# A change to a kernel

A Trainium2 kernel in Tile for eight cores. Each change is traced through the code before it is run; then its result is given, and at the end why.

## The inputs

From the reference program:

~~~python
D_MODEL = 1024
BATCH = 1
SEQ = 512
DEPTH = 1
PLE_DIM = 256
ATTN_WIDTH = D_MODEL // 2
CONV_WIDTH = D_MODEL - ATTN_WIDTH
ATTN_HEAD_DIM = 64
N_ATTN_HEADS = ATTN_WIDTH // (2 * ATTN_HEAD_DIM)
ATTN_V_DIM = 2 * ATTN_HEAD_DIM
QK_COLS = N_ATTN_HEADS * 2 * ATTN_HEAD_DIM
V_COLS = N_ATTN_HEADS * ATTN_V_DIM
IN_COLS = 2 * QK_COLS + V_COLS + 2 * CONV_WIDTH
CONV_KERNEL = 31
ROPE_THETA = 10000.0
Q_BLOCK = 128
N_PEER_HEADS = 8
N_KEYS = 128
N_EXPERTS = N_KEYS * N_KEYS
PEER_TOPK = 16
PEER_QUERY_DIM = 256
PEER_HALF = PEER_QUERY_DIM // 2
PEER_CHUNK = 128
EPS = 1e-6
kernel_name = "hymba_conv_diffattn_peer_ple"
_drawn_inputs = setup_float32
def setup_float32(seed: int = 0) -> dict:
    key = jax.random.key(0)
    ks = jax.random.split(key, 24)
    f32 = jnp.float32
    nrm = lambda k, shape, s: jax.random.normal(k, shape, f32) * s
    gain = lambda k, shape: 1.0 + 0.02 * jax.random.normal(k, shape, f32)
    L, D = DEPTH, D_MODEL
    return {
        "x": nrm(ks[0], (BATCH, SEQ, D), 1.0),
        "p": nrm(ks[1], (DEPTH, BATCH, SEQ, PLE_DIM), 1.0),
        "attn_norm_g": gain(ks[2], (L, D)),
        "w_in": nrm(ks[3], (L, D, IN_COLS), D ** -0.5),
        "lambda_q1": nrm(ks[4], (L, ATTN_HEAD_DIM), 0.1),
        "lambda_k1": nrm(ks[5], (L, ATTN_HEAD_DIM), 0.1),
        "lambda_q2": nrm(ks[6], (L, ATTN_HEAD_DIM), 0.1),
        "lambda_k2": nrm(ks[7], (L, ATTN_HEAD_DIM), 0.1),
        "subln_g": gain(ks[8], (L, ATTN_V_DIM)),
        "conv_w": nrm(ks[9], (L, CONV_KERNEL, CONV_WIDTH), CONV_KERNEL ** -0.5),
        "conv_b": nrm(ks[10], (L, CONV_WIDTH), 0.02),
        "conv_ln_g": gain(ks[11], (L, CONV_WIDTH)),
        "conv_ln_b": nrm(ks[12], (L, CONV_WIDTH), 0.02),
        "w_out": nrm(ks[13], (L, D, D), D ** -0.5),
        "ffn_norm_g": gain(ks[14], (L, D)),
        "peer_wq": nrm(ks[15], (L, D, N_PEER_HEADS * PEER_QUERY_DIM), D ** -0.5),
        "peer_keys": nrm(ks[16], (L, 2, N_KEYS, PEER_HALF), PEER_HALF ** -0.5),
        "peer_u": nrm(ks[17], (L, N_EXPERTS, D), D ** -0.5),
        "peer_v": nrm(ks[18], (L, N_EXPERTS, D), N_PEER_HEADS ** -0.5),
        "ple_norm_g": gain(ks[19], (L, D)),
        "ple_w_gate": nrm(ks[20], (L, D, D), D ** -0.5),
        "ple_w_proj": nrm(ks[21], (L, PLE_DIM, D), PLE_DIM ** -0.5),
        "final_norm_g": gain(ks[22], (D,)),
    }
def setup_float32(seed=0):
    import zlib
    import numpy as np
    out = dict(_drawn_inputs(seed))
    spreads = {}
    factors = {'subln_g': 8.811,
     'conv_ln_g': 10.033,
     'conv_ln_b': 19.228,
     'ffn_norm_g': 7.935,
     'ple_norm_g': 200.0,
     'final_norm_g': 22.378}
    for name, (base, spread) in spreads.items():
        noise = np.random.default_rng([zlib.crc32(name.encode()), seed]).standard_normal(out[name].shape)
        drawn = base * np.exp(spread * noise) if base else spread * noise
        out[name] = __import__('jax').numpy.asarray(drawn.astype(out[name].dtype))
    for name, factor in factors.items():
        out[name] = (out[name] * factor).astype(out[name].dtype)
    return out
def setup_inputs():
    return {k: jnp.asarray(v).astype(jnp.bfloat16) for k, v in setup_float32(0).items()}
~~~

## The kernel

This version passes the check below. Parts that the changes do not touch are left out, as marked.

~~~python
import numpy as np
import ml_dtypes
import concourse.bass as bass
from concourse import mybir
AL = mybir.AluOpType
AF = mybir.ActivationFunctionType
BF = mybir.dt.bfloat16
F32 = mybir.dt.float32
U32 = mybir.dt.uint32
AX = mybir.AxisListType
RG = [list(range(8))]
EIGHT = ("core_a", "core_b", "hbm")
EPS = 1e-6
# ... lines 14 to 22 left out
def _tables():
# ... lines 24 to 30 left out
    perm = np.zeros((128, 128), np.float32)
# ... lines 32 to 37 left out
    ident = np.eye(128, dtype=np.float32)
    id2 = np.concatenate([np.eye(64), np.eye(64)], axis=0)
    iot = np.tile(np.arange(128, dtype=np.float32)[None], (128, 1))
    ir = np.tile(np.repeat(np.arange(16, dtype=np.float32), 16)[None], (128, 1))
    cb = np.concatenate([ident, perm, sel.reshape(128, 64), id2, iot, ir], axis=1).astype(bf)
    pair = np.zeros((128, 128), np.float32)
# ... lines 44 to 54 left out
    sc = np.zeros((2, 128, 2), np.float32)
# ... lines 56 to 58 left out
    mk = np.zeros((2, 128, 2, 512), np.float32)
    q = np.arange(128)[:, None]
    k = np.arange(256)[None]
    for s in range(2):
        for b in range(2):
            mk[s, :, b, :256] = np.where(k <= q + 128 * b, 0.0, BIG)
            mk[s, :, b, 256:] = 0.0 if s else BIG
    return cs, cb, cf, cu, sc, mk.astype(bf)
CAND = [(0, 1, 16), (1, 1, 8), (2, 2, 5), (4, 4, 3), (8, 8, 1)]
NC = sum(a * b for _, a, b in CAND)
def kernel(tc, ins, outs):
    nc = tc.nc
    V, S, P, T, Y = nc.vector, nc.scalar, nc.gpsimd, nc.tensor, nc.sync
    ET = mybir.EngineType
    cs_n, cb_n, cf_n, cu_n, sc_n, mk_n = _tables()
    cs_d = nc.inline_tensor(cs_n, "t_cs")
    cb_d = nc.inline_tensor(cb_n, "t_cb")
# ... lines 76 to 78 left out
    mk_d = nc.inline_tensor(mk_n, "t_mk")
    def after(ins_, other):
        tc.add_manual_dep(ins_.ins, other.ins.name,
# ... lines 82 to 84 left out
    def bulk(out, in_, hold=None):
        d = Y.dma_start(out=out, in_=in_)
# ... lines 87 to 91 left out
    def exch(dst, src, pattern, gather=False, **sizes):
        with tc.collective(replica_groups=RG, shared_outs=[dst], sems=1) as cc:
            kw = dict(repeat=pattern) if gather else dict(rearrange=pattern)
            inc = cc.remote_dma_broadcast_einops(dst, src, remote_sem=cc.sems[0], sizes=sizes or None, **kw)
            cc.wait_inc(cc.sems[0], inc, acquire=[dst])
    with tc.sbuf_pool(name="const", bufs=1) as cp, \
# ... lines 98 to 100 left out
        def pmm(name="mm", shape=(128, 512), dt=F32):
            return ps.tile(list(shape), dt, name=name, tag="mm", bufs=3)
        def ptp(shape, dt=BF):
            return ps.tile(list(shape), dt, name="tp", tag="tp", bufs=1)
        def put(shape, dt=BF):
            return ps.tile(list(shape), dt, name="ut", tag="ut", bufs=2)
        def psm(shape, dt=F32, name="sm"):
            return ps.tile(list(shape), dt, name=name, tag="acc", bufs=2)
# ... lines 109 to 111 left out
        kyT = cp.tile([128, 2, 128], BF, name="kyT")
        h1 = bp.tile([128, 2, 256], F32, name="h1")
        oT = bp.tile([128, 8, 32], BF, name="oT")
        yR = bp.tile([64, 8, 2, 32], BF, name="yR")
        mTs = bp.tile([128, 8, 64], BF, name="mTs")
        mT = bp.tile([128, 8, 8, 64], BF, name="mT")
        xo = bp.tile([128, 2, 256], BF, name="xo")
        iotE = bp.tile([128, 128, 16], BF, name="iotE")
        cb = cp.tile([128, 768], BF, name="cb")
        cf = cp.tile([128, 256], F32, name="cf")
        cu = cp.tile([128, 512 + 2 * NC], U32, name="cu")
        ident, perm, sel = cb[:, 0:128], cb[:, 128:256], cb[:, 256:320].rearrange("p (j t) -> p j t", j=2)
        id2, iot, ir = cb[:, 320:384], cb[:, 384:512], cb[:, 512:768].rearrange("p (r k) -> p r k", r=16)
        pair, identf = cf[:, 0:128], cf[:, 128:256]
# ... lines 126 to 132 stand in the diff
        slg = cp.tile([128, 128], BF, name="slg")
        fing = cp.tile([128, 256], BF, name="fing")
        lam = cp.tile([128, 2], F32, name="lam")
        nlam = cp.tile([128, 1], F32, name="nlam")
# ... lines 137 to 144 stand in the diff
            rs = cp.tile(list(ms.shape), F32, name="rs" + nm)
            P.tensor_tensor(rs[:], ms, mhalf[: ms.shape[0], : ms.shape[1]], AL.pow)
            return rs
        def rstd_from(ss, scale, nm):
            ms = cp.tile([ss.shape[0], ss.shape[1]], F32, name="ms" + nm)
            V.tensor_scalar(ms[:], ss, scale, EPS, AL.mult, AL.add)
            return pw(ms[:], nm)
        uv = ins["peer_u"][0].rearrange("(a p) f -> p a f", p=128)
        ur = [None] * 16
# ... lines 154 to 157 left out
        def ugrp(n, eng):
            for _ in range(n):
                a, hf = divmod(ucount[0], 2)
                ucount[0] += 1
                pu = put([128, 4, 128])
                for k in range(4):
                    kk = hf * 4 + k
                    T.transpose(pu[:, k], ur[a][:, kk * 128:(kk + 1) * 128], ident)
                dst = UT[:, hf * 4:hf * 4 + 4, a * 128:(a + 1) * 128]
                if eng == "S" or (eng == "B" and hf):
                    S.copy(dst, pu[:])
                else:
                    V.tensor_copy(dst, pu[:])
        with tc.sbuf_pool(name="pa", bufs=1) as pa:
            xs = pa.tile([128, 4, 1024], BF, name="xs")
            W = pa.tile([128, 8, 512], BF, name="W")
# ... lines 174 to 187 stand in the diff
            for b in range(4):
                off = s_ * 256 + b * 128 if b < 2 else (1 - s_) * 256 + (b - 2) * 128
                Y.dma_start(out=xs[:, b], in_=xv[bass.ds(off, 128), :])
# ... lines 191 to 204 stand in the diff
                Y.dma_start(out=lamv[:, i], in_=ins[n][0:1, :].to_broadcast([128, 64]))
            Y.dma_start(out=slg[:], in_=ins["subln_g"][0:1, :].to_broadcast([128, 128]))
            Y.dma_start(out=cf[:], in_=cf_d[:, :])
            x2 = xv.rearrange("(b t) d -> t b d", b=2)
            for dq in range(4):
                Y.dma_start(out=xo[dq * 32:dq * 32 + 32], in_=x2[bass.ds(pid * 32, 32), :, dq * 256:dq * 256 + 256])
            for a in range(6):
                load_u(a)
            wov = ins["w_out"][0].rearrange("(k p) c -> p k c", p=128)
            for k in range(0, 8, 2):
                bulk(wo[:, k:k + 2], wov[:, k:k + 2])
            kyr = pa.tile([128, 2, 128], BF, name="kyr")
            bulk(kyr[:], ins["peer_keys"][0].rearrange("c n d -> n c d"))
            bulk(wq[:], ins["peer_wq"][0].rearrange("(k p) c -> p k c", p=128))
            bulk(cu[:], cu_d[:, :])
            for a in range(6, 12):
                load_u(a)
            ss = pa.tile([128, 8], F32, name="ss")
            msx = pa.tile([128, 4], F32, name="msx")
            rsx = pa.tile([128, 4], F32, name="rsx")
# ... lines 225 to 244 stand in the diff
                        pts[b // 2, hk] = put([128, 4, 256]) if b < 2 else pmm("pt", (128, 4, 256), BF)
                    for k in range(4):
                        kk = hk * 4 + k
                        T.transpose(pts[b // 2, hk][:, k, (b % 2) * 128:(b % 2) * 128 + 128], xs[:, b, kk * 128:(kk + 1) * 128], ident)
            def evac_x(hb):
                for kk in range(8):
                    dst, src = aT[:, kk, hb * 256:hb * 256 + 256], pts[hb, kk // 4][:, kk % 4]
                    if kk % 2:
# ... lines 253 to 350 stand in the diff
                V.scalar_tensor_tensor(lj[:], lamv[:, 2 * i], 1.0, lamv[:, 2 * i + 1], AL.mult, AL.mult, accum_out=lam[:, i:i + 1])
            S.activation(lam[:], lam[:], AF.Exp)
            V.scalar_tensor_tensor(nlam[:], lam[:, 1:2], -0.2, lam[:, 0:1], AL.add, AL.subtract)
            V.tensor_scalar(slg[:], slg[:], 0.8, None, AL.mult)
            on = pa.tile([128, 2, 128], BF, name="on")
            rz = pa.tile([128, 4], F32, name="rz")
            def combine(b):
                V.reciprocal(rz[:, 2 * b:2 * b + 2], zz[:, 2 * b:2 * b + 2])
                V.tensor_tensor(rz[:, 2 * b + 1:2 * b + 2], rz[:, 2 * b + 1:2 * b + 2], nlam[:], AL.mult)
                p1 = pa.tile([128, 512], BF, name="p1", bufs=2)
                V.tensor_scalar(p1[:], pes[2 * b + 1][:], rz[:, 2 * b + 1:2 * b + 2], None, AL.mult)
                pc = pa.tile([128, 512], BF, name="pc", bufs=2)
                V.scalar_tensor_tensor(pc[:], pes[2 * b][:], rz[:, 2 * b:2 * b + 1], p1[:], AL.mult, AL.add)
                return pc
            def tr_p(pc):
                pT = ptp([128, 4, 128])
                for kb in range(4):
                    T.transpose(pT[:, kb], pc[:, kb * 128:(kb + 1) * 128], ident)
                pcT = pa.tile([128, 4, 128], BF, name="pcT", bufs=2)
                return pT, pcT
            def pv_mm(b, pcT):
                pO = pmm("pO", (128, 128))
                for kb in range(4):
                    T.matmul(pO[:], pcT[:, kb], vt[:, kb], start=kb == 0, stop=kb == 3)
                so = pa.tile([128, 1], F32, name="so", bufs=2)
                S.activation(junk[:, :128], pO[:], AF.Square, accum_out=so[:])
                return pO, so
            def sub_norm(b, pO, so):
# ... lines 379 to 434 stand in the diff
                for k in range(8):
                    lt = oTv[:, k] if k < 4 else yc[:, k - 4]
                    for dq in range(4):
                        T.matmul(ph[dq * 32:dq * 32 + 32, b], lt[:, b * 32:b * 32 + 32], wo[:, k, dq * 256:dq * 256 + 256],
                                 start=k == 0, stop=k == 7, tile_position=(0, dq * 32))
            sh = pa.tile([128, 2], F32, name="sh")
            hn = pa.tile([128, 2, 256], BF, name="hn")
            for b in range(2):
                V.tensor_tensor(h1[:, b], ph[:, b], xo[:, b], AL.add)
                S.activation(junk[:, b * 256:b * 256 + 256], h1[:, b], AF.Square, accum_out=sh[:, b:b + 1])
            pss = psm([128, 2])
            T.matmul(pss[:], pair, sh[:], start=True, stop=True)
            rh = rstd_from(pss[:], 1.0 / 1024, "h")
            pht = ptp([128, 2, 2, 128])
            for b in range(2):
                V.tensor_scalar(hn[:, b], h1[:, b], rh[:, b:b + 1], None, AL.mult)
                for c in range(2):
                    T.transpose(pht[:, b, c], hn[:, b, c * 128:(c + 1) * 128], ident)
                V.tensor_tensor(mTs[:, :, b * 32:b * 32 + 32].rearrange("p (q c) t -> p c q t", c=2),
# ... lines 454 to 460 stand in the diff
            po = pb.tile([64, 256], BF, name="po")
            mv = mT[:].rearrange("p r k (j i) -> p k j r i", j=4)
            qT = pb.tile([128, 2, 512], BF, name="qT", tag="yr", bufs=2)
            first = None
            for c in range(2):
                pq = pmm("pq")
                for k in range(8):
                    m_ = T.matmul(pq[:].rearrange("p (j r i) -> p j r i", j=4, r=8), wq[:, k, c * 128:(c + 1) * 128], mv[:, k], start=k == 0, stop=k == 7)
                    first = first or m_
                for hb in range(2):
                    sl = slice(hb * 256, hb * 256 + 256)
                    if c:
                        S.copy(qT[:, c, sl], pq[:, sl])
# ... lines 474 to 478 left out
            vv = ins["peer_v"][0].rearrange("(a p) f -> p a f", p=128)
            for b in range(2):
                Y.dma_start(out=po[b * 32:b * 32 + 32], in_=ins["p"][0, 0][bass.ds(pid * 32 + b * 256, 32), :])
            bulk(wp[:], ins["ple_w_proj"][0].rearrange("(k p) c -> p k c", p=128))
# ... lines 483 to 486 left out
            wgv = ins["ple_w_gate"][0].rearrange("(k p) c -> p k c", p=128)
            for k in range(0, 8, 2):
                bulk(wg[:, k:k + 2], wgv[:, k:k + 2])
            fg = ins["final_norm_g"].rearrange("(o d) -> o d", o=1)
            for dq in range(4):
                Y.dma_start(out=fing[dq * 32:dq * 32 + 32], in_=fg[:, dq * 256:dq * 256 + 256].to_broadcast([32, 256]))
            psc = []
            for b in range(2):
                pscore = pmm("psc", (128, 2, 2, 128))
                for q in range(2):
                    for c in range(2):
                        T.matmul(pscore[:, q, c], qT[:, c, (b * 2 + q) * 128:(b * 2 + q + 1) * 128], kyT[:, c], start=True, stop=True)
                psc.append(pscore)
            sps = []
            for b in range(2):
                sp = pb.tile([128, 2, 2, 128], F32, name="sp", tag="ysd", bufs=2)
                V.scalar_tensor_tensor(sp[:].rearrange("p a c n -> p (a c n)").bitcast(U32), psc[b][:].rearrange("p a c n -> p (a c n)").bitcast(U32),
# ... lines 504 to 506 left out
            def a_tile(e):
                pA = pmm("pA")
                for k in range(8):
                    T.matmul(pA[:].rearrange("p (j r i) -> p j r i", j=4, r=8), UT[:, k, e * 128:(e + 1) * 128], mv[:, k], start=k == 0, stop=k == 7)
                S.activation(gA[:, e], pA[:], AF.Gelu)
            def topk(b):
# ... lines 513 to 526 left out
                for i0, ni, nj in CAND:
                    V.tensor_tensor(cd[:, :, o:o + ni * nj].rearrange("p q (i j) -> p q i j", i=ni),
                                    sv[:, :, 0, i0:i0 + ni, None].to_broadcast([128, 2, ni, nj]),
                                    sv[:, :, 1, None, 0:nj].to_broadcast([128, 2, ni, nj]), AL.add)
# ... lines 531 to 533 left out
                V.scalar_tensor_tensor(cd[:].rearrange("p q n -> p (q n)").bitcast(U32), cd[:].rearrange("p q n -> p (q n)").bitcast(U32),
                                       0xFFFFFF00, cu[:, 512:512 + 2 * NC], AL.bitwise_and, AL.bitwise_or)
                ct = pb.tile([128, 2, 16], F32, name="ct", bufs=2)
                for rnd in range(2):
                    for q in range(2):
                        V.max(ct[:, q, rnd * 8:rnd * 8 + 8], cd[:, q])
                    if rnd == 0:
                        for q in range(2):
                            V.match_replace(cd[:, q], ct[:, q, 0:8], cd[:, q], -3.0e38)
                gd = pb.tile([128, 2, 16], F32, name="gd", bufs=2)
                V.tensor_tensor(gd[:], ct[:], ct[:, :, 0:1].to_broadcast([128, 2, 16]), AL.subtract)
                ge = pb.tile([128, 2, 16], F32, name="ge", bufs=2)
                S.activation(ge[:], gd[:], AF.Exp)
                iu = pb.tile([128, 2, 2, 16], U32, name="iu", bufs=2)
                V.tensor_scalar(iu[:, :, 0], ct[:].bitcast(U32), 4, 15, AL.logical_shift_right, AL.bitwise_and)
                V.tensor_scalar(iu[:, :, 1], ct[:].bitcast(U32), 15, None, AL.bitwise_and)
# ... lines 550 to 552 left out
                V.tensor_tensor(oh[:], ir[:, None, :, :].to_broadcast([128, 4, 16, 16]), iff[:, :, None, :].to_broadcast([128, 4, 16, 16]), AL.is_equal)
                V.tensor_tensor(oh[:], oh[:], ef[:].rearrange("p q c r -> p (q c) r")[:, :, :, None].to_broadcast([128, 4, 16, 16]), AL.mult)
                val = pb.tile([128, 2, 3, 16], BF, name="val", bufs=2)
                with nc.allow_low_precision(reason="integers below 128 are exact in bf16"):
                    V.tensor_reduce(val[:, :, 0:2], oh[:].rearrange("p (q c) r k -> p q c k r", q=2), AX.X, AL.add)
                gz = pb.tile([128, 2], F32, name="gz", bufs=2)
                V.tensor_reduce(gz[:], ge[:], AX.X, AL.add)
                V.reciprocal(gz[:], gz[:])
                V.tensor_tensor(val[:, :, 2], ge[:], gz[:, :, None].to_broadcast([128, 2, 16]), AL.mult)
                return val
            def send_ix(val):
                pvl = ptp([48, 2, 128])
                for q in range(2):
                    T.transpose(pvl[:, q], val[:, q].rearrange("p v k -> p (v k)"), ident)
# ... lines 567 to 569 left out
                exch(ix[:], vs[:].rearrange("p s q i -> p s (q i)"), "R (v k) S t -> S (R k) v t", v=3, R=8)
                return ix
            def onehots(ix, u):
                oh1 = pb.tile([128, 128, 16], BF, name="oh1", tag="oh1", bufs=2)
                oh2 = pb.tile([128, 128, 16], BF, name="oh2", bufs=2)
                ts_ = slice(u * 16, u * 16 + 16)
                V.tensor_tensor(oh1[:], iotE[:], ix[:, 0:1, ts_].to_broadcast([128, 128, 16]), AL.is_equal)
                V.tensor_tensor(oh2[:], iotE[:], ix[:, 1:2, ts_].to_broadcast([128, 128, 16]), AL.is_equal)
                V.tensor_tensor(oh2[:], oh2[:], ix[:, 2:3, ts_].to_broadcast([128, 128, 16]), AL.mult)
                return oh1, oh2
            def g_mm(Gs, u, oh1, oh2):
                for t0 in range(0, 16, 4):
                    pg = put([128, 4, 128], F32)
                    for t in range(4):
                        T.matmul(pg[:, t], oh2[:, :, t0 + t], oh1[:, :, t0 + t], start=True, stop=True)
                    S.copy(Gs[:, :, u * 16 + t0:u * 16 + t0 + 4].rearrange("p e t -> p t e"), pg[:])
            Gr = []
            def send_g(Gs):
# ... lines 588 to 620 stand in the diff
                T.transpose(ppt[:, k], po[:, k * 128:(k + 1) * 128], ident[0:64, 0:64])
            pT2 = pb.tile([128, 2, 64], BF, name="pT2")
            S.copy(pT2[:], ppt[:])
            pe_ = pmm("pe_", (128, 2, 256))
            for b in range(2):
                for k in range(2):
                    for dq in range(4):
                        T.matmul(pe_[dq * 32:dq * 32 + 32, b], pT2[:, k, b * 32:b * 32 + 32], wp[:, k, dq * 256:dq * 256 + 256],
                                 start=k == 0, stop=k == 1, tile_position=(0, dq * 32))
            eh = pb.tile([128, 2, 256], F32, name="eh")
            S.mul(eh[:], pe_[:], 0.5)
            def make_h(j):
                b, q = divmod(j, 2)
                H = pb.tile([128, 16, 8, 16], BF, name="H", bufs=2)
                for e0 in range(0, 16, 4):
                    V.tensor_tensor(H[:, e0:e0 + 4], gA[:, e0:e0 + 4, j * 128:(j + 1) * 128].rearrange("p e (r i) -> p e r i", r=8),
                                    Gr[b][:, :, e0:e0 + 4, q * 16:(q + 1) * 16].rearrange("p r e i -> p e r i"), AL.mult)
                return H
            ysd, yrr, accs = {}, {}, {}
            def y_mm(j, dh, H, e0=0, e1=16):
                if dh == 0 and e0 == 0:
                    ysd[j] = pb.tile([128, 1024], BF, name="ysd", tag="ysd", bufs=2)
                if e0 == 0:
                    ysd[j, dh] = pmm("pY")
                pY = ysd[j, dh]
                for e in range(e0, e1):
                    T.matmul(pY[:], H[:, e].rearrange("p r i -> p (r i)"), VV[e][:, dh * 512:dh * 512 + 512], start=e == 0, stop=e == 15)
                if e1 == 16:
                    if dh:
                        V.tensor_copy(ysd[j][:, 512:1024], pY[:])
                    else:
                        S.copy(ysd[j][:, 0:512], pY[:])
            def send_y(j):
                yr = pb.tile([128, 1024], BF, name="yr", tag="yr", bufs=2)
                exch(yr[:], ysd[j][:], "R (S i) d -> S (R i) d", S=8, R=8)
                yrr[j] = yr
            def reduce_y(j):
                b, q = divmod(j, 2)
                if q == 0:
                    accs[b] = psm((128, 256), name="acc")
                for dq in range(4):
                    T.matmul(accs[b][dq * 32:dq * 32 + 32, :], sel[:, q], yrr[j][:, dq * 256:dq * 256 + 256],
                             start=q == 0, stop=q == 1, tile_position=(0, dq * 32))
            fb = {}
            def fin0(b):
                h2 = pb.tile([128, 256], F32, name="h2", bufs=2)
                V.tensor_tensor(h2[:], accs[b][:], h1[:, b], AL.add)
                jk = pb.tile([128, 256], BF, name="jk", bufs=2)
                s1 = pb.tile([128, 1], F32, name="s1", bufs=2)
                S.activation(jk[:], h2[:], AF.Square, accum_out=s1[:])
# ... lines 671 to 701 stand in the diff
                s3 = pb.tile([128, 1], F32, name="s3", bufs=2)
                S.activation(jk[:], h3[:], AF.Square, accum_out=s3[:])
                fb[b] = (h3, s3)
            def fin4(b):
                h3, s3 = fb[b]
                pn = psm((128, 1), name="pn")
                T.matmul(pn[:], pair, s3[:], start=True, stop=True)
                r3 = rstd_from(pn[:], 1.0 / 1024, "f%d" % b)
                of = pb.tile([128, 256], BF, name="of", bufs=2)
                V.scalar_tensor_tensor(of[:], h3[:], r3[:], fing[:], AL.mult, AL.mult)
                og = pb.tile([128, 8, 256], BF, name="og", tag="oh1", bufs=2)
                exch(og[:], of[:], "R p d -> S p R d", gather=True)
                for dq in range(4):
                    Y.dma_start(out=outs[0][0][b * 256:(b + 1) * 256, dq * 256:dq * 256 + 256].rearrange("(r i) d -> i r d", r=8),
                                in_=og[dq * 32:dq * 32 + 32])
            H0 = make_h(0)
            od = onehots(ix1, 1)
# ... lines 719 to 728 left out
            reduce_y(0)
            H2 = make_h(2)
            y_mm(1, 1, H1)
            send_y(1)
            y_mm(2, 0, H2, 0, 12)
            reduce_y(1)
            fin0(0)
            H3 = make_h(3)
# ... lines 737 to 743 stand in the diff
            send_y(2)
            y_mm(3, 0, H3, 0, 8)
            fin4(0)
            y_mm(3, 0, H3, 8, 16)
            reduce_y(2)
            y_mm(3, 1, H3)
            send_y(3)
# ... lines 751 to 756 stand in the diff
~~~

## The check

Each version is built for the chip and then run in the instruction-level simulator with its race detector on. The run must end, and the outputs must be finite and agree with the reference within bounds. A version can fail by a data race, a semaphore race, a deadlock, NaN or inf, wrong values, a read of memory that it has not written, or a refusal by the build. The simulator fills memory that was never written with NaN and refuses most reads of bytes that still belong to an earlier tile. Tile gives a tile its slot at its first write; tiles of one tag take their slots in the order in which the code first writes them, while other ready work may be reordered; a deadlock over slots is found when the kernel is built. The race detector takes semaphore waits and drains, with what follows from them, as order. Queue order serves between TensorE's matmuls and transposes, except in the row-tile case below; on another engine it does not order a compute instruction's write after an earlier compute instruction's read, whatever the distance. It also counts as data races, when nothing orders them, two engines on one PSUM bank and 32-partition quadrant, reads included; two matmuls from different row tiles of one tiling mode into one bank and quadrant; and two Pool instructions in which different Q7 cores both read or both write the same 16 partitions, the cores being counted from each operand's start partition. A wait on an engine's compute instruction covers its earlier compute instructions. Most reads of SBUF or PSUM bytes last written under another tensor's name are refused, padding included.

## Change 1, to the kernel above

~~~diff
--- before.py
+++ after.py
@@ -126,7 +126,10 @@
         ones = cp.tile([128, 128], F32, name="ones")
         onesb = cp.tile([128, 1], BF, name="onesb")
         mhalf = cp.tile([128, 4], F32, name="mhalf")
-        vrow = cp.tile([48, 128], BF, name="vrow")
+        vrow = cp.tile([8, 128], BF, name="vrow")
+        vrow2 = cp.tile([48, 128], BF, name="vrow2")
+        junk0 = cp.tile([128, 4], F32, name="junk0")
+        epst = cp.tile([128, 1], F32, name="epst")
         gT = cp.tile([128, 48], F32, name="gT")
         lnT = gT[:, 40:48]
         lamv = cp.tile([128, 4, 64], BF, name="lamv")
@@ -137,8 +140,9 @@
         sc = cp.tile([128, 2], F32, name="sc")
         cbb = cp.tile([128, 1], BF, name="cbb")
         cbf = cp.tile([128, 1], F32, name="cbf")
-        V.memset(vrow[:].bitcast(U32), 0)
         V.memset(mhalf[:], -0.5)
+        V.memset(epst[:], EPS)
+        V.memset(vrow2[:].bitcast(U32), 0)
         V.memset(ones[:], 1.0)
         V.memset(onesb[:], 1.0)
         def pw(ms, nm):
@@ -174,14 +178,12 @@
             cst = pa.tile([128, 2, 512], F32, name="cst")
             mk = pa.tile([128, 2, 512], BF, name="mk")
             xv = ins["x"][0]
+            warm = psm((128, 256), name="warm")
+            for i in range(18):
+                T.matmul(warm[:], cb[:, 0:128], cb[:, 0:256], start=True, stop=True)
             S.dma_start(out=cb[:, 0:256], in_=cb_d[:, 0:256])
             S.dma_start(out=vrow[0:8], in_=ins["attn_norm_g"][0].rearrange("(k p) -> k p", p=128))
-            S.dma_start(out=vrow[8:16], in_=ins["ffn_norm_g"][0].rearrange("(k p) -> k p", p=128))
-            S.dma_start(out=vrow[16:24], in_=ins["ple_norm_g"][0].rearrange("(k p) -> k p", p=128))
-            S.dma_start(out=vrow[24:39], in_=ins["conv_w"][0].rearrange("k c -> (k c)")[0:1920].rearrange("(k p) -> k p", p=128))
-            S.dma_start(out=vrow[39:40, 0:64], in_=ins["conv_w"][0, 30:31, :])
-            S.dma_start(out=vrow[40:44], in_=ins["conv_ln_g"][0].rearrange("(k p) -> k p", p=128))
-            S.dma_start(out=vrow[44:48], in_=ins["conv_ln_b"][0].rearrange("(k p) -> k p", p=128))
+            S.activation(junk0[:], mhalf[:], AF.Square)
             pid = Y.partition_id()
             s_ = pid % 2
             h_ = pid // 2
@@ -191,14 +193,20 @@
             wv = ins["w_in"][0].rearrange("(k p) c -> p k c", p=128)
             Y.dma_start(out=W[:, :, 128:256], in_=wv[:, :, bass.ds(h_ * 128 + 512, 128)])
             Y.dma_start(out=W[:, :, 0:128], in_=wv[:, :, bass.ds(h_ * 128, 128)])
+            Y.dma_start(out=cst[:, :, 0:256], in_=cs_d[:, :, bass.ds(s_ * 256, 256)])
+            Y.dma_start(out=cst[:, :, 256:512], in_=cs_d[:, :, bass.ds((1 - s_) * 256, 256)])
             Y.dma_start(out=W[:, :, 448:512], in_=wv[:, :, bass.ds(pid * 64 + 2048, 64)])
             Y.dma_start(out=W[:, :, 384:448], in_=wv[:, :, bass.ds(pid * 64 + 1536, 64)])
-            Y.dma_start(out=cst[:, :, 0:256], in_=cs_d[:, :, bass.ds(s_ * 256, 256)])
-            Y.dma_start(out=cst[:, :, 256:512], in_=cs_d[:, :, bass.ds((1 - s_) * 256, 256)])
+            Y.dma_start(out=vrow2[8:16], in_=ins["ffn_norm_g"][0].rearrange("(k p) -> k p", p=128))
+            Y.dma_start(out=vrow2[16:24], in_=ins["ple_norm_g"][0].rearrange("(k p) -> k p", p=128))
+            Y.dma_start(out=vrow2[24:39], in_=ins["conv_w"][0].rearrange("k c -> (k c)")[0:1920].rearrange("(k p) -> k p", p=128))
+            Y.dma_start(out=vrow2[39:40, 0:64], in_=ins["conv_w"][0, 30:31, :])
+            Y.dma_start(out=vrow2[40:44], in_=ins["conv_ln_g"][0].rearrange("(k p) -> k p", p=128))
+            Y.dma_start(out=vrow2[44:48], in_=ins["conv_ln_b"][0].rearrange("(k p) -> k p", p=128))
+            Y.dma_start(out=cb[:, 256:768], in_=cb_d[:, 256:768])
+            Y.dma_start(out=mk[:], in_=mk_d[bass.ds(s_, 1), :, :, :].rearrange("o p b k -> (o p) b k"))
             Y.dma_start(out=W[:, :, 256:384], in_=wv[:, :, bass.ds(h_ * 128 + 1024, 128)])
-            Y.dma_start(out=cb[:, 256:768], in_=cb_d[:, 256:768])
             Y.dma_start(out=sc[:], in_=sc_d[bass.ds(s_, 1), :, :].rearrange("o p b -> (o p) b"))
-            Y.dma_start(out=mk[:], in_=mk_d[bass.ds(s_, 1), :, :, :].rearrange("o p b k -> (o p) b k"))
             Y.dma_start(out=cbb[0:64], in_=ins["conv_b"][0].rearrange("(c o) -> c o", o=1))
             Y.dma_start(out=cbb[64:128], in_=ins["conv_b"][0].rearrange("(c o) -> c o", o=1))
             for i, n in enumerate(["lambda_q1", "lambda_k1", "lambda_q2", "lambda_k2"]):
@@ -225,20 +233,14 @@
             junk = pa.tile([128, 1024], BF, name="junk")
             junk2 = pa.tile([128, 1024], BF, name="junk2")
             aT = pa.tile([128, 8, 512], BF, name="aT")
-            S.activation(junk[:], xs[:, 0], AF.Square, scale=0.03125, accum_out=ss[:, 0:1])
-            V.scalar_tensor_tensor(junk2[:], xs[:, 1], 1.0 / 1024, xs[:, 1], AL.mult, AL.mult, accum_out=ss[:, 1:2])
-            S.activation(junk[:], xs[:, 2], AF.Square, scale=0.03125, accum_out=ss[:, 2:3])
-            pv_ = ptp([128, 48])
-            T.transpose(pv_[:], vrow[:], ident[0:48, 0:48])
+            pts = {}
             def finish_norm(b, two=False):
+                P.tensor_tensor(msx[:, b:b + 1], ss[:, b:b + 1], epst[:], AL.add)
                 if two:
-                    V.scalar_tensor_tensor(msx[:, b:b + 1], ss[:, b:b + 1], EPS, ss[:, b + 1:b + 2], AL.add, AL.add)
-                else:
-                    V.tensor_scalar(msx[:, b:b + 1], ss[:, b:b + 1], EPS, None, AL.add)
+                    P.tensor_tensor(msx[:, b:b + 1], msx[:, b:b + 1], ss[:, b + 1:b + 2], AL.add)
                 P.tensor_tensor(rsx[:, b:b + 1], msx[:, b:b + 1], mhalf[:, 0:1], AL.pow)
             def scale_x(b):
                 V.tensor_scalar(xs[:, b], xs[:, b], rsx[:, b:b + 1], None, AL.mult)
-            pts = {}
             def transpose_x(b):
                 for hk in range(2):
                     if b % 2 == 0:
@@ -253,98 +255,103 @@
                         S.activation(dst, src, AF.Copy, scale=gT[:, kk:kk + 1])
                     else:
                         V.tensor_scalar(dst, src, gT[:, kk:kk + 1], None, AL.mult)
+            S.activation(junk[:], xs[:, 0], AF.Square, scale=0.03125, accum_out=ss[:, 0:1])
             finish_norm(0)
+            V.scalar_tensor_tensor(junk2[:], xs[:, 1], 1.0 / 1024, xs[:, 1], AL.mult, AL.mult, accum_out=ss[:, 1:2])
             finish_norm(1)
-            V.tensor_copy(gT[:], pv_[:])
+            S.activation(junk[:], xs[:, 2], AF.Square, scale=0.03125, accum_out=ss[:, 2:3])
+            finish_norm(2)
+            pv_ = ptp([128, 8])
+            T.transpose(pv_[:], vrow[:], ident[0:8, 0:8])
+            V.tensor_copy(gT[:, 0:8], pv_[:])
             scale_x(0)
             transpose_x(0)
             V.scalar_tensor_tensor(junk2[:, 0:512], xs[:, 3, 0:512], 1.0 / 1024, xs[:, 3, 0:512], AL.mult, AL.mult, accum_out=ss[:, 3:4])
             S.activation(junk[:, 0:512], xs[:, 3, 512:1024], AF.Square, scale=0.03125, accum_out=ss[:, 4:5])
+            finish_norm(3, two=True)
             scale_x(1)
             transpose_x(1)
-            finish_norm(2)
-            finish_norm(3, two=True)
+            scale_x(2)
+            scale_x(3)
+            transpose_x(2)
+            transpose_x(3)
             evac_x(0)
-            scale_x(2)
-            transpose_x(2)
-            scale_x(3)
-            transpose_x(3)
             evac_x(1)
-            V.tensor_scalar(gT[:, 24:48], gT[:, 24:48], 0.5, None, AL.mult)
             qk = pa.tile([128, 768], BF, name="qk")
             zb = pa.tile([128, 768], BF, name="zb")
+            t1 = pa.tile([128, 768], F32, name="t1")
+            t2 = pa.tile([128, 768], F32, name="t2")
+            th = pa.tile([64, 512], F32, name="th")
+            vt = pa.tile([128, 4, 128], BF, name="vt")
+            D = pa.tile([128, 16, 64], BF, name="D")
+            U = pa.tile([128, 2, 286], BF, name="U")
+            mx = pa.tile([128, 4], F32, name="mx")
+            zz = pa.tile([128, 4], F32, name="zz")
+            pes = []
             pzk = pmm("pz")
             for k in range(8):
                 T.matmul(pzk[:], W[:, k, 128:256], aT[:, k], start=k == 0, stop=k == 7)
             pzq = psm((128, 256), name="pzq")
             for k in range(8):
-                T.matmul(pzq[:, 0:256], W[:, k, 0:128], aT[:, k, 0:256], start=k == 0, stop=k == 7)
+                T.matmul(pzq[:], W[:, k, 0:128], aT[:, k, 0:256], start=k == 0, stop=k == 7)
             S.copy(zb[:, 256:768], pzk[:])
-            S.activation(zb[:, 0:256], pzq[:, 0:256], AF.Copy, scale=-0.125)
+            S.activation(zb[:, 0:256], pzq[:], AF.Copy, scale=-0.125)
+            V.memset(U[:].bitcast(U32), 0)
+            V.tensor_tensor(t1[:, 256:768], pzk[:], cst[:, 0], AL.mult)
+            V.scalar_tensor_tensor(t1[:, 0:256], pzq[:], -0.125, cst[:, 0, 0:256], AL.mult, AL.mult)
             prk = pmm("pr")
             T.matmul(prk[:], perm, zb[:, 256:768], start=True, stop=True)
-            t1 = pa.tile([128, 768], F32, name="t1")
-            t2 = pa.tile([128, 768], F32, name="t2")
-            V.tensor_tensor(t1[:, 256:768], pzk[:], cst[:, 0], AL.mult)
-            V.scalar_tensor_tensor(t1[:, 0:256], pzq[:, 0:256], -0.125, cst[:, 0, 0:256], AL.mult, AL.mult)
-            pcg = pmm("pcg")
+            prq = psm((128, 256), name="prq")
+            T.matmul(prq[:], perm, zb[:, 0:256], start=True, stop=True)
+            V.tensor_tensor(t2[:, 256:768], prk[:], cst[:, 1], AL.mult)
+            V.tensor_tensor(qk[:, 256:768], t1[:, 256:768], t2[:, 256:768], AL.add)
+            V.tensor_tensor(t2[:, 0:256], prq[:], cst[:, 1, 0:256], AL.mult)
+            V.tensor_tensor(qk[:, 0:256], t1[:, 0:256], t2[:, 0:256], AL.add)
+            pcg = pmm("pcg", (64, 512))
             for k in range(8):
-                for hf in range(2):
-                    T.matmul(pcg[hf * 64:hf * 64 + 64, :], W[:, k, 448:512], aT[:, k], start=k == 0, stop=k == 7)
-            prq = psm((128, 256), name="prq")
-            T.matmul(prq[:, 0:256], perm, zb[:, 0:256], start=True, stop=True)
-            V.tensor_tensor(t2[:, 256:768], prk[:], cst[:, 1], AL.mult)
-            V.tensor_tensor(t2[:, 0:256], prq[:, 0:256], cst[:, 1, 0:256], AL.mult)
-            V.tensor_tensor(qk[:], t1[:], t2[:], AL.add)
-            th = pa.tile([128, 512], F32, name="th")
+                T.matmul(pcg[:], W[:, k, 448:512], aT[:, k], start=k == 0, stop=k == 7)
             S.activation(th[:], pcg[:], AF.Tanh, scale=0.5)
-            pcv = pmm("pcv")
-            for k in range(8):
-                for hf in range(2):
-                    T.matmul(pcv[hf * 64:hf * 64 + 64, :], W[:, k, 384:448], aT[:, k], start=k == 0, stop=k == 7)
-            D = pa.tile([128, 16, 64], BF, name="D")
-            P.tensor_tensor(D[:], id2[:, None, :].to_broadcast([128, 16, 64]), gT[:, 24:40, None].to_broadcast([128, 16, 64]), AL.mult)
-            P.tensor_copy(iotE[:], iot[:, :, None].to_broadcast([128, 128, 16]))
-            mx = pa.tile([128, 4], F32, name="mx")
-            zz = pa.tile([128, 4], F32, name="zz")
-            sms, pes = [], []
-            def scores(b, c):
-                pS = pmm("pS")
-                T.matmul(pS[:], qk[c * 64:c * 64 + 64, b * 128:(b + 1) * 128], qk[c * 64:c * 64 + 64, 256:768], start=True, stop=True)
+            pv2 = ptp([128, 48])
+            T.transpose(pv2[:], vrow2[:], ident[0:48, 0:48])
+            S.copy(gT[:, 8:48], pv2[:, 8:48])
+            def scores(b, c, tile):
+                T.matmul(tile[:], qk[c * 64:c * 64 + 64, b * 128:(b + 1) * 128], qk[c * 64:c * 64 + 64, 256:768], start=True, stop=True)
                 i = b * 2 + c
                 sm = pa.tile([128, 512], F32, name="sm_", bufs=4)
-                V.tensor_tensor_reduce(sm[:], pS[:], mk[:, b], 1.0, 3.0e38, AL.add, AL.min, mx[:, i:i + 1])
+                V.tensor_tensor_reduce(sm[:], tile[:], mk[:, b], 1.0, 3.0e38, AL.add, AL.min, mx[:, i:i + 1])
                 pe = pa.tile([128, 512], BF, name="pe", bufs=4)
                 S.activation(pe[:], sm[:], AF.Exp, bias=mx[:, i:i + 1], scale=-1.0, accum_out=zz[:, i:i + 1])
                 pes.append(pe)
-            U = pa.tile([128, 2, 286], BF, name="U")
-            V.memset(U[:].bitcast(U32), 0)
+            scores(0, 0, pmm("pS"))
+            scores(0, 1, pmm("pS"))
+            pcv = pmm("pcv", (64, 512))
+            for k in range(8):
+                T.matmul(pcv[:], W[:, k, 384:448], aT[:, k], start=k == 0, stop=k == 7)
+            V.tensor_scalar(gT[:, 24:48], gT[:, 24:48], 0.5, None, AL.mult)
+            P.tensor_tensor(D[:], id2[:, None, :].to_broadcast([128, 16, 64]), gT[:, 24:40, None].to_broadcast([128, 16, 64]), AL.mult)
             V.tensor_copy(cbf[:], cbb[:])
-            for hf in range(2):
-                r = slice(hf * 64, hf * 64 + 64)
-                V.scalar_tensor_tensor(U[r, :, 30 - hf:286 - hf], th[r].rearrange("p (b t) -> p b t", b=2), 1.0,
-                                       pcv[r].rearrange("p (b t) -> p b t", b=2), AL.add, AL.mult)
-            for hf in range(2):
-                r = slice(hf * 64, hf * 64 + 64)
-                n = 30 - hf
-                for b in range(2):
-                    V.tensor_scalar(U[r, b, 0:n], U[r, 1 - b, 256:256 + n], sc[r, b:b + 1], None, AL.mult)
-            scores(0, 0)
-            scores(0, 1)
+            V.scalar_tensor_tensor(U[0:64, :, 30:286], th[:].rearrange("p (b t) -> p b t", b=2), 1.0,
+                                   pcv[:].rearrange("p (b t) -> p b t", b=2), AL.add, AL.mult)
+            for b in range(2):
+                V.tensor_scalar(U[0:64, b, 0:30], U[0:64, 1 - b, 256:286], sc[0:64, b:b + 1], None, AL.mult)
+            V.tensor_copy(U[64:128, :, 0:285], U[0:64, :, 1:286])
+            scores(1, 0, put([128, 512], F32))
+            scores(1, 1, put([128, 512], F32))
             pvv = pmm("pv", (128, 4, 128))
-            for b in range(4):
+            def v_mm(b):
                 for k in range(8):
                     T.matmul(pvv[:, b], aT[:, k, b * 128:(b + 1) * 128], W[:, k, 256:384], start=k == 0, stop=k == 7)
-            vt = pa.tile([128, 4, 128], BF, name="vt")
+            v_mm(0)
+            v_mm(1)
             pyc = psm((128, 256), name="pyc")
             for m in range(16):
                 for b in range(2):
                     T.matmul(pyc[b * 64:b * 64 + 64, :], D[:, m], U[:, b, 2 * m:2 * m + 256], start=m == 0, stop=m == 15)
+            v_mm(2)
+            v_mm(3)
             ys = pa.tile([128, 256], BF, name="ys")
             S.activation(ys[:], pyc[:], AF.Identity, bias=cbf[:])
             exch(yR[:], ys[:], "R (h p) (S i) -> S p R h i", h=2, S=8)
-            scores(1, 0)
-            scores(1, 1)
             S.copy(vt[:], pvv[:])
             lj = pa.tile([128, 64], F32, name="lj")
             for i in range(2):
@@ -379,56 +386,61 @@
                 ro = rstd_from(so[:], 1.0 / 128, "o%d" % b)
                 V.scalar_tensor_tensor(on[:, b], pO[:], ro[:, 0:1], slg[:], AL.mult, AL.mult)
             pc0 = combine(0)
+            pc1 = combine(1)
             pT, pcT0 = tr_p(pc0)
-            pc1 = combine(1)
+            ugrp(2, "S")
             V.tensor_copy(pcT0[:], pT[:])
             pO0, so0 = pv_mm(0, pcT0)
             pT, pcT1 = tr_p(pc1)
+            ugrp(1, "S")
             V.tensor_copy(pcT1[:], pT[:])
             pO1, so1 = pv_mm(1, pcT1)
+            ugrp(1, "S")
             yF = pa.tile([128, 4, 2, 32], BF, name="yF")
             V.tensor_copy(yF[0:64], yR[:, 0::2])
             V.tensor_copy(yF[64:128, :, 0], yR[:, 1::2, 1])
             V.tensor_copy(yF[64:128, :, 1], yR[:, 1::2, 0])
+            yv = yF[:].rearrange("p k b i -> p k (b i)")
             sub_norm(0, pO0, so0)
-            sub_norm(1, pO1, so1)
-            oTs = pa.tile([128, 256], BF, name="oTs")
-            pTo = ptp([128, 256])
-            for b in range(2):
-                T.transpose(pTo[:, b * 128:(b + 1) * 128], on[:, b], ident)
-            V.tensor_copy(oTs[:], pTo[:])
-            exch(oT[:], oTs[:], "R p (S i) -> S p R i", S=8)
-            yv = yF[:].rearrange("p k b i -> p k (b i)")
             yq = pa.tile([128, 4, 64], BF, name="yq")
             V.tensor_tensor(yq[:], yv, yv, AL.mult)
+            sub_norm(1, pO1, so1)
             pst = psm([64, 2])
             for w, src in ((0, yv), (1, yq)):
                 for k in range(4):
                     T.matmul(pst[:, w:w + 1], src[:, k], onesb[:], start=k == 0, stop=k == 3)
+            oTs = pa.tile([128, 256], BF, name="oTs")
+            pTo = ptp([128, 256])
+            T.transpose(pTo[:, 0:128], on[:, 0], ident)
+            T.transpose(pTo[:, 128:256], on[:, 1], ident)
             st = pa.tile([64, 4], F32, name="st")
             V.tensor_scalar(st[:, 0:2], pst[:], 1.0 / 512, None, AL.mult)
             V.scalar_tensor_tensor(st[:, 2:3], st[:, 0:1], st[:, 0:1], st[:, 1:2], AL.mult, AL.subtract)
             rl = rstd_from(st[:, 2:3], -1.0, "ln")
-            ugrp(4, "B")
+            V.tensor_copy(oTs[:], pTo[:])
+            exch(oT[:], oTs[:], "R p (S i) -> S p R i", S=8)
+            ugrp(2, "S")
             dg = pa.tile([64, 2, 64], F32, name="dg")
             V.tensor_scalar(dg[:, 0], identf[0:64, 0:64], rl[:], None, AL.mult)
             V.tensor_scalar(dg[:, 1], dg[:, 0], st[:, 0:1], None, AL.mult)
             pbc = psm([128, 2, 64])
             T.matmul(pbc[:].rearrange("p a t -> p (a t)"), ones[0:64, :], dg[:].rearrange("p a t -> p (a t)"), start=True, stop=True)
-            ugrp(2, "S")
             yn = pa.tile([128, 4, 64], F32, name="yn")
             yt = pa.tile([128, 4, 64], F32, name="yt")
             V.tensor_tensor(yn[:], yv, pbc[:, 0:1, :].to_broadcast([128, 4, 64]), AL.mult)
             V.tensor_tensor(yn[:], yn[:], pbc[:, 1:2, :].to_broadcast([128, 4, 64]), AL.subtract)
+            yz = pa.tile([128, 4, 64], F32, name="yz")
             for k in range(4):
                 S.activation(yt[:, k], yn[:, k], AF.Tanh, scale=lnT[:, k:k + 1], bias=lnT[:, 4 + k:5 + k])
-                V.tensor_scalar(yn[:, k], yn[:, k], lnT[:, k:k + 1], lnT[:, 4 + k:5 + k], AL.mult, AL.add)
+                V.tensor_scalar(yz[:, k], yn[:, k], lnT[:, k:k + 1], lnT[:, 4 + k:5 + k], AL.mult, AL.add)
+            ugrp(4, "S")
             yc = pa.tile([128, 4, 64], BF, name="yc")
-            V.scalar_tensor_tensor(yc[:], yt[:], 1.0, yn[:], AL.add, AL.mult)
+            V.scalar_tensor_tensor(yc[:], yt[:], 1.0, yz[:], AL.add, AL.mult)
             pk = ptp([128, 256])
             for c in range(2):
                 T.transpose(pk[:, c * 128:(c + 1) * 128], kyr[:, c], ident)
             V.tensor_copy(kyT[:].rearrange("p c n -> p (c n)"), pk[:])
+            P.tensor_copy(iotE[:], iot[:, :, None].to_broadcast([128, 128, 16]))
             ph = pmm("ph", (128, 2, 256))
             oTv = oT[:].rearrange("p (h s) i -> p h (s i)", s=2)
             for b in range(2):
@@ -454,7 +466,7 @@
                                 pht[:, b].rearrange("p c (q t) -> p c q t", q=4),
                                 gT[:, 8:16].rearrange("p (q c) -> p c q", c=2)[:, :, :, None].to_broadcast([128, 2, 4, 32]), AL.mult)
             exch(mT[:], mTs[:], "R p k t -> S p R k t", gather=True)
-            ugrp(18, "B")
+            ugrp(8, "B")
         with tc.sbuf_pool(name="pb", bufs=1, reuse_waits="tile") as pb:
             wg = bp.tile([128, 8, 1024], BF, name="wg", tag="wog")
             wp = pb.tile([128, 2, 1024], BF, name="wp")
@@ -588,33 +600,34 @@
                 g = pb.tile([128, 8, 16, 32], BF, name="Gr", bufs=2)
                 exch(g[:].rearrange("p r e t -> p r (e t)"), Gs[:].rearrange("p (s e) t -> p s (e t)", s=8), "R p S f -> S p R f")
                 Gr.append(g)
-            for e in range(5):
+            for e in range(4):
                 a_tile(e)
             val0 = topk(0)
+            a_tile(4)
             ugrp(2, "S")
             a_tile(5)
             ix0 = send_ix(val0)
+            ugrp(2, "S")
             a_tile(6)
             ugrp(2, "S")
             a_tile(7)
+            ugrp(2, "S")
+            val1 = topk(1)
             a_tile(8)
-            ugrp(2, "S")
             a_tile(9)
-            val1 = topk(1)
             a_tile(10)
-            ugrp(2, "S")
-            a_tile(11)
             ix1 = send_ix(val1)
             oa = onehots(ix0, 0)
+            a_tile(11)
             a_tile(12)
-            a_tile(13)
+            ob = onehots(ix0, 1)
             Gs0 = pb.tile([128, 128, 32], BF, name="Gs", bufs=1)
             g_mm(Gs0, 0, *oa)
-            ob = onehots(ix0, 1)
-            a_tile(14)
+            a_tile(13)
             g_mm(Gs0, 1, *ob)
             send_g(Gs0)
             oc = onehots(ix1, 0)
+            a_tile(14)
             a_tile(15)
             ppt = ptp([128, 2, 64])
             for k in range(2):
@@ -671,31 +684,29 @@
                 fb[b] = (h2, s1, jk)
             def fin1(b):
                 h2, s1, jk = fb[b]
-                pn = psm((128, 1), name="pn")
-                T.matmul(pn[:], pair, s1[:], start=True, stop=True)
-                r2 = rstd_from(pn[:], 1.0 / 1024, "p%d" % b)
                 n2 = pb.tile([128, 256], BF, name="n2", bufs=2)
-                V.tensor_scalar(n2[:], h2[:], r2[:], None, AL.mult)
-                V.tensor_tensor(h2[:], h2[:], eh[:, b], AL.add)
-                fb[b] = (h2, n2, jk)
-            def fin2(b):
-                h2, n2, jk = fb[b]
+                V.tensor_copy(n2[:], h2[:])
                 pnt = ptp([128, 2, 128])
                 for c in range(2):
                     T.transpose(pnt[:, c], n2[:, c * 128:(c + 1) * 128], ident)
+                pn = psm((128, 1), name="pn")
+                T.matmul(pn[:], pair, s1[:], start=True, stop=True)
                 nT = pb.tile([128, 8, 32], BF, name="nT", bufs=2)
                 V.tensor_tensor(nT[:].rearrange("p (q c) t -> p c q t", c=2), pnt[:].rearrange("p c (q t) -> p c q t", q=4),
                                 gT[:, 16:24].rearrange("p (q c) -> p c q", c=2)[:, :, :, None].to_broadcast([128, 2, 4, 32]), AL.mult)
-                fb[b] = (h2, nT, jk)
+                r2 = rstd_from(pn[:], 1.0 / 1024, "p%d" % b)
+                V.tensor_scalar(r2[:], r2[:], 0.5, None, AL.mult)
+                V.tensor_tensor(h2[:], h2[:], eh[:, b], AL.add)
+                fb[b] = (h2, nT, jk, r2)
             def fin3(b):
-                h2, nT, jk = fb[b]
+                h2, nT, jk, r2 = fb[b]
                 pgt = psm((128, 256), name="pgt")
                 for k in range(8):
                     for dq in range(4):
                         T.matmul(pgt[dq * 32:dq * 32 + 32, :], nT[:, k], wg[:, k, dq * 256:dq * 256 + 256],
                                  start=k == 0, stop=k == 7, tile_position=(0, dq * 32))
                 tg = pb.tile([128, 256], F32, name="tg", bufs=2)
-                S.activation(tg[:], pgt[:], AF.Tanh, scale=0.5)
+                S.activation(tg[:], pgt[:], AF.Tanh, scale=r2[:])
                 h3 = pb.tile([128, 256], F32, name="h3", bufs=2)
                 V.tensor_tensor(h3[:], tg[:], eh[:, b], AL.mult)
                 V.tensor_tensor(h3[:], h3[:], h2[:], AL.add)
@@ -737,7 +748,6 @@
             y_mm(2, 0, H2, 12, 16)
             fin1(0)
             y_mm(2, 1, H2, 0, 8)
-            fin2(0)
             y_mm(2, 1, H2, 8, 12)
             fin3(0)
             y_mm(2, 1, H2, 12, 16)
@@ -751,6 +761,5 @@
             reduce_y(3)
             fin0(1)
             fin1(1)
-            fin2(1)
             fin3(1)
             fin4(1)
~~~

### Trace

1. The hunks in order.
   - Tiles: `vrow` shrinks to [8,128]. New are `vrow2` [48,128] BF, `junk0` and `epst`.
   - Memsets: `vrow2` and `epst` are now filled, and the memset of `vrow` is gone.
   - Warm-up: 18 matmuls into `warm` (tag acc) read `cb[:, 0:256]`. Six loads move from S into `vrow2` on Y, and S gets a Square of `mhalf`.
   - Loads: `cst`, `mk` and `cb[:, 256:768]` change place.
   - Norm: `finish_norm` moves to Pool with `epst`, `pv_` is [128,8], and the order of scale, transpose and evacuation changes.
   - Attention and conv: `pcg` and `pcv` become 64 rows, and `pv2` fills `gT[:, 8:48]`. `scores` takes a tile, two of them from tag ut. `U`'s lower half is duplicated by a copy, and `v_mm` is split.
   - Combine and output: the `ugrp` calls are redistributed, `yz` is new, `iotE` is filled later, and the last `ugrp(18, "B")` becomes `ugrp(8, "B")`.
   - PEER: `a_tile`, `ugrp` and `onehots` are reordered.
   - Final: `fin1` and `fin2` merge, with `r2` applied as the Tanh scale.

2. `vrow` has 8 rows, and `S.dma_start(out=vrow[0:8], ...)` writes all of them. The transpose takes [8,128] with `ident[0:8, 0:8]` into [128,8], and `gT[:, 0:8]` gets it. All eight columns are written before `evac_x` scales by `gT[:, kk:kk + 1]`.

3. `vrow2`: the memset as U32 covers 48 x 64 words. Rows 8 to 47 are then loaded, rows 0 to 7 stay 0, and row 39 keeps zeros in columns 64:128. `S.copy(gT[:, 8:48], pv2[:, 8:48])` leaves columns 0:8 alone. The 0.5 scaling of 24:48 comes after it, and `D` after that. Nothing here is unwritten.

4. The warm-up lines are `warm = psm((128, 256), name="warm")`, then `for i in range(18): T.matmul(warm[:], cb[:, 0:128], cb[:, 0:256], start=True, stop=True)`. Who writes `cb` before them? `cb` is created by `cb = cp.tile([128, 768], BF, name="cb")`. The memsets after it name `mhalf`, `epst`, `vrow2`, `ones` and `onesb`. The views `ident, perm, sel` and `id2, iot, ir` write nothing. The first printed writer is `S.dma_start(out=cb[:, 0:256], in_=cb_d[:, 0:256])`, which stands after the loop.
   - Trip 0: stationary operand 128 x 128 BF and moving operand 128 x 256 BF, both from `cb`. No earlier write exists for a dependency to point at.
   - Trips 9 and 17 read the same bytes. The DMA gains only a write-after-read edge on them, so it comes after all 18.
   - Could the reordering of ready work put the DMA first? The traced read precedes the write, so the recorded edge runs from matmul to DMA.
   - Unprinted lines 154 to 157 stand between `ur` and `ugrp` and do not show their content. Nothing printed suggests a write of `cb` there.

   So every schedule reads `cb[:, 0:256]` before anything is written in it. `cb` also has no slot by a first write at that point. That `warm` has no reader does not remove the operand reads.

5. `warm` output: 256 fp32 is 1 KiB, which fits one bank. `start=True` overwrites on each trip, and no consumer sees the value. The next acc tiles (`pzq`, `prq`) clear by their own `start`, so harm is confined to the operand read.

6. `finish_norm` on Pool: `ss`, `epst`, `msx` and `mhalf` are SBUF, so no PSUM operand reaches GpSimd. All operands start at partition 0, so each core stays on its own 16 partitions. For b=3 the second add reads `ss[:, 4:5]`, written by the S Square before the call. Closed.

7. x transposes: b=0,1 take the two ut slots. b=2,3 take two mm slots of 3, each [128,4,256] BF at 2048 bytes, one bank. `evac_x(0)` and `evac_x(1)` free them before `pzk` needs more than the third. No cycle is seen.

8. Conv: `U[0:64, :, 30:286]` is written from `th` and `pcv`, both starting at partition 0. Columns 0:30 follow for each b from `256:286`. Then `V.tensor_copy(U[64:128, :, 0:285], U[0:64, :, 1:286])` gives the shift by one: old column 29 of the lower half held t=0, and new column 29 takes upper column 30, also t=0. Column 285 stays 0 from the memset. At m=15 the window 30:286 reads it against tap row 39's zero half. The values agree.

9. `scores(1, *)` use `put([128, 512], F32)`, 2048 bytes and one bank each. Their tag is free after `evac_x(0)`. The two row tiles (c=0 and c=1) write different PSUM tiles, so different banks. This holds.

10. How many `ugrp` units are there? `UT` needs 16 blocks x 2 halves = 32.
    - Before: 4 + 2 + 18 = 24, then 2+2+2+2 = 8 among the `a_tile` calls, total 32.
    - After: 2 + 1 + 1 + 2 + 4 + 8 = 18, then 2+2+2+2 = 8, total 26.

    With `a, hf = divmod(ucount[0], 2)`, units 0 to 25 fill a = 0 to 12, so a = 13, 14 and 15 are never written by a printed line. Unit 26 would be a=13, hf=0.

11. Correction to be tested on step 10: can left-out lines hold the other six? They are unchanged, and the earlier total with them could not exceed 32, since `ur = [None] * 16`. The printed calls already made 32, so no further `ugrp` fits there. `a_tile(4)` needs 10 units and 18 are done. `a_tile(12)` needs 26 and 26 are done. `a_tile(13)` reads `UT[:, k, 13 * 128:14 * 128]`, whose bytes have no writer. That is a second read of unwritten memory, certain on every schedule but far later.

12. Final stage: `n2` is now the unscaled h2 in bf16. The row factor `r2` times 0.5 goes into `scale=r2[:]`, a [128,1] pointer, which ACTIVATE takes. Tanh(0.5·r·g) is unchanged algebraically. `V.tensor_tensor(h2[:], ...)` follows the copy in program order, so Tile orders it. `yz` removes an in-place write. `iotE` is filled before `onehots`.

13. Weighing. Two faults are certain: the warm-up reads `cb[:, 0:256]` before its only printed load, and `UT` blocks 13 to 15 have no writer. The first is met at the start on every core. Both are of one kind, a read of memory that was never written. A build refusal over the missing slot or a report worded as NaN is the remaining alternative. The forecast is that the run is refused at the first warm-up matmul.

Verdict before the run: it reads memory that it has not written, or goes out of bounds (chance of passing: 2 in 100).

### Result

The version read memory that it had not written, or went out of bounds.

~~~text
concourse.bass_interp.WorkerFailure: Worker process crashed during simulation: 1 (exit code 1), 2 (exit code 1), 3 (exit code 1), 4 (exit code 1), 5 (exit code 1), 7 (exit code 1), 8 (exit code 1)
Worker 1 raised RuntimeError: Attempt to read data for sbuf tensor cb_116 (id: 17) accessed memory that's uninitialized
(The other workers' errors are in this exception's `raised`, and on stderr.)
~~~

## Trying a fix

Step 4 found it: the message's uninitialized `cb_116` is the `cb` read by `T.matmul(warm[:], ...)`. The load of `cb[:, 0:256]` must stand before the loop. Steps 10 and 11 found the same slip in `UT`: six units must return, so `ugrp(8, "B")` becomes `ugrp(14, "B")`.

~~~diff
--- before.py
+++ after.py
@@ -179,8 +179,8 @@
             mk = pa.tile([128, 2, 512], BF, name="mk")
             xv = ins["x"][0]
+            S.dma_start(out=cb[:, 0:256], in_=cb_d[:, 0:256])
             warm = psm((128, 256), name="warm")
             for i in range(18):
                 T.matmul(warm[:], cb[:, 0:128], cb[:, 0:256], start=True, stop=True)
-            S.dma_start(out=cb[:, 0:256], in_=cb_d[:, 0:256])
             S.dma_start(out=vrow[0:8], in_=ins["attn_norm_g"][0].rearrange("(k p) -> k p", p=128))
             S.activation(junk0[:], mhalf[:], AF.Square)
@@ -467,5 +467,5 @@
                                 gT[:, 8:16].rearrange("p (q c) -> p c q", c=2)[:, :, :, None].to_broadcast([128, 2, 4, 32]), AL.mult)
             exch(mT[:], mTs[:], "R p k t -> S p R k t", gather=True)
-            ugrp(8, "B")
+            ugrp(14, "B")
         with tc.sbuf_pool(name="pb", bufs=1, reuse_waits="tile") as pb:
             wg = bp.tile([128, 8, 1024], BF, name="wg", tag="wog")
~~~

Every warm-up matmul now depends on the load of exactly the columns it reads. The units before `pb` become 2+1+1+2+4+14 = 24, as before the change, and the four later pairs give 32, ahead of `a_tile(13)`. Unprinted loads of `ur` likely keep their old place relative to unit 24. The remaining risk is a fault hidden behind the first, in the reordered tiles or exchanges, since the simulator stopped at its start. Chance of passing: 85 in 100.

The patched version passed the check.

The run confirms that the two edits together pass; neither was run alone, so the second fault was never shown by a message, and the patched version was not run on a chip. The patch cures both reads. It gives up a warm-up that starts before the load of `cb`. The six units could also go to another `ugrp` call ahead of `a_tile(13)` (not run). The forecast's words on unprinted loads of `ur` are a guess, marked likely.

## Why change 1 failed

The deciding rule is the check's own: a matmul's read of memory never written is refused, whether or not its result is used. Dependencies follow program order, so a read traced before any write has no writer to wait for. Before the change there was no warm-up loop, and the printed uses of `ident` followed the load. The same rule covers `UT`: each block that `a_tile` reads needs its units first, and the old counts made all 32.

On a chip the warm-up read alone would do no damage to the result: `warm` has no reader, and by the Trainium skill's PSUM page a first matmul with `first_mm` overwrites the data, so later `acc` tiles do not inherit it. Only the checker objects to this one (not run). The six missing half blocks of `UT` would harm a chip's output (not run).

The trace in hindsight. The forecast was right, and step 4 decided it. Steps 10 and 11 also hold by recount, but the failing run stopped before it could show the second fault; the patched version mends both at once. Step 4 left open that unprinted lines write `cb`; the message settles that in its favour. Step 11's reasoning about left-out `ugrp` calls was not tested alone. The crash came in simulation, so the missing-slot doubt of steps 4 and 13 did not stop the build.

To carry over. When warm-up matmuls are added or a block is moved, find the first write of each operand above its first read, even if the result is unused. When helper calls that share a counter are redistributed, add up the units done before each reader against the units its block needs, here two for each block of `UT`.
